# A change to a kernel

A Trainium2 kernel in Tile. Each change is traced through the code before it is run; then its result is given, and at the end why.

## The inputs

From the reference program:

~~~python
D_MODEL = 2048
BATCH = 1
SEQ = 256
DEPTH = 2
HEAD_DIM = 128
N_HEADS = D_MODEL // HEAD_DIM
MIX_WIDTH = N_HEADS * HEAD_DIM
A_HEADS = N_HEADS // 2
A_KV_HEADS = max(1, A_HEADS // 4)
A_GROUP = A_HEADS // A_KV_HEADS
A_Q = A_HEADS * HEAD_DIM
A_KV = A_KV_HEADS * HEAD_DIM
B_HEADS = N_HEADS - A_HEADS
B_QK_DIM = HEAD_DIM // 2
B_V_DIM = HEAD_DIM
B_QK2 = B_HEADS * 2 * B_QK_DIM
B_V = B_HEADS * B_V_DIM
GATE_EVEN = A_Q + B_V
IN_EVEN = A_Q + 2 * A_KV + 2 * B_QK2 + B_V + GATE_EVEN
C_HEADS = N_HEADS
C_WIDTH = C_HEADS * HEAD_DIM
C_PATTERNS = ((128, 1), (512, 4), (2048, 16))
IN_ODD = 4 * C_WIDTH
GRID_W = 64
ROPE_THETA = 10000.0
ROPE_PAIRS = HEAD_DIM // 4
Q_BLOCK = 128
NORM_EPS = 1e-6
SUBLN_EPS = 1e-5
NEG_INF = -1e30
kernel_name = 'hybrid_gqa_diff_dilated_encoder'
_drawn_inputs = setup_inputs
def setup_inputs(seed: int = 0) -> dict:
    key = jax.random.key(seed)
    ks = jax.random.split(key, 16)
    n_even = (DEPTH + 1) // 2
    n_odd = DEPTH // 2
    f32 = jnp.float32
    def gain(k, shape):
        return 1.0 + 0.02 * jax.random.normal(k, shape, f32)
    return {
        'x': jax.random.normal(ks[0], (BATCH, SEQ, D_MODEL), f32),
        'ln_even_g': gain(ks[1], (n_even, D_MODEL)),
        'w_in_even': jax.random.normal(ks[2], (n_even, D_MODEL, IN_EVEN), f32) * D_MODEL ** -0.5,
        'a_q_norm_g': gain(ks[3], (n_even, HEAD_DIM)),
        'a_k_norm_g': gain(ks[4], (n_even, HEAD_DIM)),
        'b_lambda_q1': 0.1 * jax.random.normal(ks[5], (n_even, B_QK_DIM), f32),
        'b_lambda_k1': 0.1 * jax.random.normal(ks[6], (n_even, B_QK_DIM), f32),
        'b_lambda_q2': 0.1 * jax.random.normal(ks[7], (n_even, B_QK_DIM), f32),
        'b_lambda_k2': 0.1 * jax.random.normal(ks[8], (n_even, B_QK_DIM), f32),
        'b_subln_g': gain(ks[9], (n_even, B_V_DIM)),
        'w_out_even': jax.random.normal(ks[10], (n_even, MIX_WIDTH, D_MODEL), f32) * MIX_WIDTH ** -0.5,
        'ln_odd_g': gain(ks[11], (n_odd, D_MODEL)),
        'w_in_odd': jax.random.normal(ks[12], (n_odd, D_MODEL, IN_ODD), f32) * D_MODEL ** -0.5,
        'w_out_odd': jax.random.normal(ks[13], (n_odd, C_WIDTH, D_MODEL), f32) * C_WIDTH ** -0.5,
        'final_norm_g': gain(ks[14], (D_MODEL,)),
    }
def setup_inputs(seed=0):
    import zlib
    import numpy as np
    out = dict(_drawn_inputs(seed))
    spreads = {}
    factors = {'ln_even_g': 4.059,
     'a_q_norm_g': 8.0,
     'a_k_norm_g': 8.0,
     'b_lambda_q1': 8.0,
     'b_lambda_q2': 2.794,
     'b_lambda_k2': 4.288,
     'b_subln_g': 7.581,
     'ln_odd_g': 8.0,
     'final_norm_g': 2.785}
    for name, (base, spread) in spreads.items():
        noise = np.random.default_rng([zlib.crc32(name.encode()), seed]).standard_normal(out[name].shape)
        drawn = base * np.exp(spread * noise) if base else spread * noise
        out[name] = __import__('jax').numpy.asarray(drawn.astype(out[name].dtype))
    for name, factor in factors.items():
        out[name] = (out[name] * factor).astype(out[name].dtype)
    return out
~~~

## The kernel

This version passes the check below.

~~~python
import math
from contextlib import ExitStack, nullcontext
import numpy as np
import concourse.bass as bass
import concourse.tile as tile
from concourse import mybir
from concourse.masks import make_identity
F32 = mybir.dt.float32
F32R = mybir.dt.float32r
AF = mybir.ActivationFunctionType
ALU = mybir.AluOpType
AX = mybir.AxisListType
PSUM = bass.MemoryType.PSUM
P = 128
D = 2048
S = 256
HD = 128
NK = D // P
NT = S // P
A_KV0 = 1024
B_Q0 = 1536
B_K0 = 2560
B_V0 = 3584
GATE_E = 4608
GRID_W = 64
ROPE_PAIRS = HD // 4
ROPE_THETA = 10000.0
C_PATTERNS = ((128, 1), (512, 4), (2048, 16))
NORM_EPS = 1e-6
SUBLN_EPS = 1e-5
NEG_INF = -1e30
WARM = 10
CHUNKS = ((0, 512), (512, 512), (1024, 512), (1536, 256), (1792, 256))
LAMBDA_INIT = 0.8 - 0.6 * math.exp(0.0)
def shape_constants():
    f = np.float32
    pos = np.arange(S)
    rows = (pos // GRID_W).astype(f)
    cols = (pos % GRID_W).astype(f)
    inv = (f(ROPE_THETA) ** (-np.arange(ROPE_PAIRS, dtype=f) / f(ROPE_PAIRS))).astype(f)
    ar, ac = rows[:, None] * inv[None], cols[:, None] * inv[None]
    cr, sr, cc, sc = np.cos(ar), np.sin(ar), np.cos(ac), np.sin(ac)
    ct = np.concatenate([cr, cr, cc, cc], 1).astype(f)
    st = np.concatenate([-sr, sr, -sc, sc], 1).astype(f)
    rope = np.stack([ct, st], 1).reshape(NT, P, 2, HD).transpose(1, 0, 2, 3)
    dist = np.abs(pos[:, None] - pos[None, :])
    count = np.zeros((S, S), np.int64)
    for window, dil in C_PATTERNS:
        half = window // (2 * dil)
        count += (dist % dil == 0) & (dist // dil <= half)
    mask = np.where(count > 0, np.log(np.maximum(count, 1)), NEG_INF).astype(f)
    geo = np.stack([dist.astype(f), mask], 0).reshape(2, NT, P, S).transpose(2, 0, 1, 3)
    return np.ascontiguousarray(rope), np.ascontiguousarray(geo)
def job_columns(name):
    if name == "even":
        cols = [(A_KV0, 512)]
        for g in range(4):
            c = g * 256
            cols += [(c, 256), (GATE_E + c, 256), (GATE_E + 1024 + c, 256), (B_Q0 + c, 256), (B_K0 + c, 256), (B_V0 + c, 256)]
        return cols
    if name == "odd":
        return [(i * D + g * 256, 256) for g in range(8) for i in (3, 0, 1, 2)]
    return list(CHUNKS)
def blocked(w, name):
    parts = []
    for c0, wd in job_columns(name):
        b = w[:, c0:c0 + wd].reshape(-1, 1024 // wd, P, wd).transpose(0, 2, 1, 3)
        parts.append(b.reshape(-1, P, 1024))
    return np.concatenate(parts, 0)
def block_index(name):
    where, n = {}, 0
    for c0, wd in job_columns(name):
        where[c0] = n
        n += D * wd // (P * 1024)
    return where
def trunk(ctx, tc, x, xt, w_even, w_oe, w_odd, w_oo, gain_cols, rows, final_g, rope_c, geo_c, out):
    nc = tc.nc
    x2 = x[0]
    out2 = out[0]
    w_even, w_oe, w_odd, w_oo = ((w, block_index(n)) for w, n in
                                 ((w_even, "even"), (w_oe, "out"), (w_odd, "odd"), (w_oo, "out")))
    const = ctx.enter_context(tc.tile_pool(name="const", bufs=1))
    keep = ctx.enter_context(tc.tile_pool(name="keep", bufs=1))
    wpool = ctx.enter_context(tc.tile_pool(name="wpool", bufs=3))
    acts = ctx.enter_context(tc.tile_pool(name="acts", bufs=16))
    heads = ctx.enter_context(tc.tile_pool(name="heads", bufs=2))
    work = ctx.enter_context(tc.tile_pool(name="work", bufs=2))
    small = ctx.enter_context(tc.tile_pool(name="small", bufs=4))
    acc = ctx.enter_context(tc.tile_pool(name="acc", bufs=4, space=PSUM))
    att = ctx.enter_context(tc.tile_pool(name="att", bufs=4, space=PSUM))
    V, A, G, T = nc.vector, nc.scalar, nc.gpsimd, nc.tensor
    def f(ap):
        return ap.bitcast(F32)
    tok = keep.tile([P, NT, D], F32, name="tok")
    gcol = const.tile([P, 2 * NK + 1], F32, name="gcol")
    A.dma_start(gcol, gain_cols)
    ones = const.tile([P, P], F32, name="ones")
    G.memset(ones, 1.0)
    ident = const.tile([P, P], F32, name="ident")
    make_identity(nc, ident)
    nhalf = const.tile([P, 8], F32, name="nhalf")
    G.memset(nhalf, -0.5)
    idle = att.tile([P, 512], F32, tag="att", name="idle")
    for _ in range(WARM):
        T.matmul(idle[:, :P], ones, ones, start=True, stop=True)
    loads, splits = [], []
    def wgroup(wb, c0, wd, kg, into=None, pieces=1):
        w, where = wb
        kn = 1024 // wd
        raw = wpool.tile([P, 1024], F32, tag="raw", name="raw")
        if into is None:
            hi = wpool.tile([P, kn, wd], F32R, tag="hi", name="hi")
            lo = wpool.tile([P, kn, wd], F32R, tag="lo", name="lo")
        else:
            hi, lo = into
        rv = raw.rearrange("p (k c) -> p k c", k=kn)
        n = kn // pieces
        for i in range(pieces):
            ks = slice(i * n, (i + 1) * n)
            cs = slice(i * n * wd, (i + 1) * n * wd)
            loads.append(nc.sync.dma_start(raw[:, cs], w[where[c0] + kg][:, cs]))
            with tc.high_priority():
                A.activation(hi[:, ks], rv[:, ks], AF.Copy)
                splits.append(V.tensor_sub(lo[:, ks], rv[:, ks], f(hi[:, ks])))
        return hi, lo
    def mm3(ps, ah, al, bh, bl, start, stop):
        T.matmul(ps, ah, bh, start=start, stop=False)
        T.matmul(ps, ah, bl, start=False, stop=False)
        T.matmul(ps, al, bh, start=False, stop=stop)
    def job_t(w, c0, wd, a, before=None):
        kn = 1024 // wd
        ps = [acc.tile([P, 512], F32, tag="acc", name=f"acc_t{t}")[:, :wd] for t in range(NT)]
        for kg in range(NK // kn):
            if before:
                before(kg)
            hi, lo = wgroup(w, c0, wd, kg, pieces=2 if before and kg == 0 and wd == 512 else 1)
            for t in range(NT):
                for kk in range(kn):
                    k = kg * kn + kk
                    ts = slice(t * P, (t + 1) * P)
                    mm3(ps[t], a[k][:, 0, ts], a[k][:, 1, ts], hi[:, kk], lo[:, kk], k == 0, k == NK - 1)
        return ps
    def job_e(w, c0, wd, a):
        kn = 1024 // wd
        ps = [acc.tile([P, 512], F32, tag="acc", name=f"acc_e{b}")[:, :S] for b in range(wd // P)]
        for kg in range(NK // kn):
            hi, lo = wgroup(w, c0, wd, kg)
            for b in range(wd // P):
                for kk in range(kn):
                    k = kg * kn + kk
                    bs = slice(b * P, (b + 1) * P)
                    mm3(ps[b], hi[:, kk, bs], lo[:, kk, bs], a[k][:, 0], a[k][:, 1], k == 0, k == NK - 1)
        return ps
    gsub = const.tile([P, 1], F32, name="gsub")
    V.tensor_scalar_mul(gsub, gcol[:, 2 * NK:2 * NK + 1], 1.0 - LAMBDA_INIT)
    UG = 4
    ug = [acts.tile([P, UG, 2, S], F32R, tag="u", name="u", bufs=NK // UG) for _ in range(NK // UG)]
    u = [ug[k // UG][:, k % UG] for k in range(NK)]
    def make_u(k, src, gain):
        A.activation(u[k][:, 0], src, AF.Copy, scale=gain)
        V.scalar_tensor_tensor(u[k][:, 1], src, gain, f(u[k][:, 0]), op0=ALU.mult, op1=ALU.subtract)
    def rsqrt_mean(ss, n, eps, width, tag="r"):
        r = small.tile([P, 8], F32, tag=tag, name=tag, bufs=2)[:, :width]
        V.tensor_scalar(r, ss, 1.0 / n, eps, op0=ALU.mult, op1=ALU.add)
        G.tensor_tensor(r, r, nhalf[:, :width], op=ALU.pow)
        return r
    def square_sum(part, src):
        sq = work.tile([P, 512], F32, tag="sq", name="sq", bufs=1)[:, :src.shape[-1]]
        A.activation(sq, src, AF.Square, accum_out=part)
    def token_stats(parts, scale):
        ss = small.tile([P, NT], F32, tag="ss", name="ss")
        V.reduce_sum(ss, parts, axis=AX.X)
        rstd = small.tile([P, NT], F32, tag="rstd", name="rstd", bufs=2)
        V.tensor_copy(rstd, rsqrt_mean(ss, D, NORM_EPS, NT))
        rs = small.tile([P, NT], F32, tag="rs", name="rs", bufs=2)
        V.tensor_scalar_mul(rs, rstd, scale)
        ps = att.tile([P, 512], F32, tag="att", name="bps")
        for t in range(NT):
            diag = work.tile([P, S], F32, tag="yf", name="diag")[:, :P]
            V.tensor_scalar_mul(diag, ident, rstd[:, t:t + 1])
            T.matmul(ps[:, t * P:(t + 1) * P], ones, diag, start=True, stop=True)
        bc = heads.tile([P, S], F32, tag="bc", name="bc", bufs=1)
        V.tensor_copy(bc, ps[:, :S])
        return rstd, rs, bc
    def split(hi, lo, src):
        A.activation(hi, src, AF.Copy)
        V.tensor_sub(lo, src, f(hi))
    def evac_q(ps, n=2):
        t = heads.tile([P, 2, 2, S], F32R, tag="q", name="q", bufs=2)
        for b in range(n):
            split(t[:, b, 0], t[:, b, 1], ps[b])
        return t
    def evac_k(ps, bc):
        t = heads.tile([P, 2, 2, S], F32R, tag="k", name="k", bufs=2)
        kf = work.tile([P, 2, S], F32, tag="kf", name="kf")
        for b in range(2):
            V.tensor_mul(kf[:, b], ps[b], bc)
        split(t[:, :, 0], t[:, :, 1], kf)
        return t
    def evac_q64(ps):
        t = heads.tile([P, 2, 2, S], F32R, tag="q", name="q", bufs=2)
        for b in range(2):
            for j in range(2):
                js, other = slice(64 * j, 64 * j + 64), slice(64 - 64 * j, 128 - 64 * j)
                A.activation(t[js, b, j], ps[b][js], AF.Copy)
                V.tensor_sub(t[other, b, j], ps[b][js], f(t[js, b, j]))
        return t
    def evac_k64(ps, bc):
        kh = heads.tile([P, 2, 2, S], F32R, tag="k", name="kh", bufs=2)
        kl = heads.tile([P, 2, 2, S], F32R, tag="k", name="kl", bufs=2)
        for j in range(2):
            js = slice(64 * j, 64 * j + 64)
            kd = work.tile([P, 2, S], F32, tag="kf", name="kd")
            for b in range(2):
                for i in range(2):
                    V.tensor_mul(kd[64 * i:64 * i + 64, b], ps[b][js], bc[js])
            split(kh[:, :, j], kl[:, :, j], kd)
        return kh, kl
    def evac_v(ps, rstd, c0=0, wd=256, tag="v"):
        v = heads.tile([P, NT, 2, 256], F32R, tag=tag, name=tag, bufs=1 if tag == "va" else 2)
        for t in range(NT):
            src = ps[t][:, c0:c0 + wd]
            A.activation(v[:, t, 0, :wd], src, AF.Copy, scale=rstd[:, t:t + 1])
            V.scalar_tensor_tensor(v[:, t, 1, :wd], src, rstd[:, t:t + 1], f(v[:, t, 0, :wd]), op0=ALU.mult, op1=ALU.subtract)
        return v
    def evac_gate(ps, bc):
        gt = heads.tile([P, 2, S], F32, tag="gate", name="gate", bufs=3)
        for b in range(2):
            V.tensor_mul(gt[:, b], ps[b], bc)
        e = work.tile([P, 2, S], F32, tag="e", name="e")
        A.activation(e, gt, AF.Exp, scale=-1.0)
        V.tensor_scalar_add(e, e, 1.0)
        for b in range(2):
            for c in range(0, S, S // 4):
                V.reciprocal(e[:, b, c:c + S // 4], e[:, b, c:c + S // 4])
        V.tensor_mul(gt, gt, e)
        return gt
    y = [None] * NK
    def bank():
        return att.tile([P, 512], F32, tag="att", name="bank")
    def scores(sp, qh, ql, kh, kl):
        for t in range(NT):
            ts = slice(t * P, (t + 1) * P)
            o = sp[:, t * S:(t + 1) * S]
            T.matmul(o, qh[:, ts], kh, start=t == 0, stop=False)
            T.matmul(o, qh[:, ts], kl, start=False, stop=False)
            T.matmul(o, ql[:, ts], kh, start=False, stop=t == NT - 1)
        return sp.rearrange("p (t k) -> p t k", t=NT)
    def softmax_parts(s, e):
        nm = small.tile([P, NT], F32, tag="nm", name="nm")
        V.tensor_reduce(nm, s, axis=AX.X, op=ALU.max, negate=True)
        den = small.tile([P, NT], F32, tag="den", name="den")
        for t in range(NT):
            A.activation(e[:, t], s[:, t], AF.Exp, bias=nm[:, t:t + 1], accum_out=den[:, t:t + 1])
        rden = small.tile([P, NT], F32, tag="rden", name="rden")
        V.reciprocal(rden, den)
        return rden
    def stile():
        return work.tile([P, 512], F32, tag="s", name="s", bufs=4).rearrange("p (t k) -> p t k", t=NT)
    def transposed(p, ps):
        for kt in range(NT):
            for t in range(NT):
                T.transpose(ps[:, kt * S + t * P:kt * S + (t + 1) * P], p[:, t, kt * P:(kt + 1) * P], ident)
        ph = heads.tile([P, NT, S], F32R, tag="ph", name="ph")
        pl = heads.tile([P, NT, S], F32R, tag="pl", name="pl")
        pv = ps.rearrange("p (t k) -> p t k", t=NT)
        split(ph, pl, pv)
        return ph, pl
    def finish_y(h, src, gate):
        yf = work.tile([P, S], F32, tag="yf", name="yf")
        V.tensor_mul(yf, src, gate)
        y[h] = acts.tile([P, 2, S], F32R, tag="y", name="y")
        split(y[h][:, 0], y[h][:, 1], yf)
    def weighted_v(h, p, v, vs, gate, ps):
        ph, pl = transposed(p, ps)
        o = ps[:, :S]
        for kt in range(NT):
            mm3(o, v[:, kt, 0, vs], v[:, kt, 1, vs], ph[:, kt], pl[:, kt], kt == 0, kt == NT - 1)
        finish_y(h, o, gate)
    def head_a(h, q, k, v, vs, gate):
        ps = bank()
        sp = scores(ps, q[:, 0], q[:, 1], k[:, 0], k[:, 1])
        p = stile()
        rden = softmax_parts(sp, p)
        for t in range(NT):
            V.tensor_scalar_mul(p[:, t], p[:, t], rden[:, t:t + 1])
        weighted_v(h, p, v, vs, gate, ps)
    def biased(sp, rs, bias):
        s = stile()
        for t in range(NT):
            V.scalar_tensor_tensor(s[:, t], sp[:, t], rs[:, t:t + 1], bias[:, t], op0=ALU.mult, op1=ALU.add)
        return s
    def alibi(slope, masked):
        b = work.tile([P, NT, S], F32, tag="bias", name="bias", bufs=2)
        G.tensor_scalar_mul(b, geo[:, 0], -slope)
        if masked:
            G.tensor_add(b, b, geo[:, 1])
        return b
    def head_b(h, i, q, kh, kl, v, vs, gate, rs):
        bias = alibi(2.0 ** -(i + 1), False)
        es, rd = [], []
        ps = [bank(), bank()]
        for j in range(2):
            for t in range(NT):
                o, qs = ps[j][:, t * S:(t + 1) * S], q[:, j, t * P:(t + 1) * P]
                T.matmul(o, qs, kh[:, j], start=t == 0, stop=False)
                T.matmul(o, qs, kl[:, j], start=False, stop=t == NT - 1)
            sp = ps[j].rearrange("p (t k) -> p t k", t=NT)
            s = biased(sp, rs, bias)
            rd.append(softmax_parts(s, s))
            es.append(s)
        V.tensor_scalar_mul(rd[1], rd[1], nlam[:, 0:1])
        p, e2 = es
        for t in range(NT):
            V.tensor_scalar_mul(p[:, t], p[:, t], rd[0][:, t:t + 1])
            V.scalar_tensor_tensor(p[:, t], e2[:, t], rd[1][:, t:t + 1], p[:, t], op0=ALU.mult, op1=ALU.add)
        ph, pl = transposed(p, ps[0])
        o = ps[1][:, :S]
        for kt in range(NT):
            mm3(o, v[:, kt, 0, vs], v[:, kt, 1, vs], ph[:, kt], pl[:, kt], kt == 0, kt == NT - 1)
        on = work.tile([P, S], F32, tag="on", name="on")
        A.copy(on, o)
        ss = small.tile([P, NT], F32, tag="ss", name="ss")
        ot, rb = ps[0][:, :S], ps[0][:, S:]
        for t in range(NT):
            ts = slice(t * P, (t + 1) * P)
            T.transpose(ot[:, ts], on[:, ts], ident)
            square_sum(ss[:, t:t + 1], ot[:, ts])
        r = rsqrt_mean(ss, HD, SUBLN_EPS, NT, "rb")
        for t in range(NT):
            T.transpose(rb[:, t * P:(t + 1) * P], r[:, t:t + 1].to_broadcast([P, P]), ident)
        V.scalar_tensor_tensor(on, on, gsub[:, 0:1], gate, op0=ALU.mult, op1=ALU.mult)
        finish_y(h, rb, on)
    def head_c(h, q, k, v, vs, gate, rs):
        bias = alibi(float(np.exp2(np.float32(-8.0 * (h + 1) / 16))), True)
        ps = bank()
        sp = scores(ps, q[:, 0], q[:, 1], k[:, 0], k[:, 1])
        p = biased(sp, rs, bias)
        rden = softmax_parts(p, p)
        for t in range(NT):
            V.tensor_scalar_mul(p[:, t], p[:, t], rden[:, t:t + 1])
        weighted_v(h, p, v, vs, gate, ps)
    parts = small.tile([P, NT, 4], F32, tag="parts", name="parts", bufs=1)
    def load_tok(i):
        t, cs = i // 2, slice(i % 2 * 1024, i % 2 * 1024 + 1024)
        with tc.issue_after(loads[-1].ins):
            nc.sync.dma_start(tok[:, t, cs], x2[t * P:(t + 1) * P, cs])
        for c in range(2):
            square_sum(parts[:, t, 2 * (i % 2) + c:2 * (i % 2) + c + 1], tok[:, t, cs.start + c * 512:cs.start + c * 512 + 512])
    def before(kg):
        xk = acts.tile([P, 2, S], F32, tag="y", name="xk")
        n = 1 if kg == 0 else 2
        for k in range(0, 2, n):
            with tc.issue_after(loads[-1].ins) if loads else nullcontext():
                nc.sync.dma_start(xk[:, k:k + n], xt[:, 2 * kg + k:2 * kg + k + n])
        for k in range(2):
            make_u(2 * kg + k, xk[:, k], gcol[:, 2 * kg + k:2 * kg + k + 1])
    ps_kv = job_t(w_even, A_KV0, 512, u, before)
    rope = work.tile([P, NT, 2, HD], F32, tag="e", name="rope")
    G.dma_start(rope, rope_c)
    geo = const.tile([P, 2, NT, S], F32, name="geo")
    G.dma_start(geo, geo_c)
    row = work.tile([P, 512], F32, tag="e", name="row")
    G.dma_start(row, rows.to_broadcast([P, 512]))
    hg = row[:, :256].rearrange("p (i e) -> p i e", i=2)
    lams = row[:, 256:].rearrange("p (i e) -> p i e", i=4)
    rq = const.tile([P, 2, NT, 2, HD], F32, name="rq")
    lp = small.tile([P, 2, 64], F32, tag="lp", name="lp", bufs=1)
    lsum = small.tile([P, 2], F32, tag="lsum", name="lsum", bufs=1)
    nlam = const.tile([P, 1], F32, name="nlam")
    with tc.issue_after(splits[-1].ins):
        for i in range(2):
            sc = 1.0 / math.sqrt(HD) if i == 0 else 1.0
            gs = hg[:, i].rearrange("p (s h e) -> p s h e", s=2, h=2)
            for t in range(NT):
                V.scalar_tensor_tensor(rq[:, i, t, 0], rope[:, t, 0], sc, hg[:, i], op0=ALU.mult, op1=ALU.mult)
                o4 = rq[:, i, t, 1].rearrange("p (s h e) -> p s h e", s=2, h=2)
                s4 = rope[:, t, 1].rearrange("p (s h e) -> p s h e", s=2, h=2)
                for hh in range(2):
                    V.scalar_tensor_tensor(o4[:, :, hh], s4[:, :, hh], sc, gs[:, :, 1 - hh], op0=ALU.mult, op1=ALU.mult)
            V.tensor_mul(lp[:, i], lams[:, 2 * i], lams[:, 2 * i + 1])
        V.reduce_sum(lsum, lp, axis=AX.X)
        A.activation(lsum, lsum, AF.Exp)
        V.tensor_scalar(nlam, lsum[:, 1:2], lsum[:, 0:1], -LAMBDA_INIT, op0=ALU.subtract, op1=ALU.add)
    def tok_heads(ps, i):
        z = work.tile([P, NT, 2 * HD], F32, tag="z", name="z")
        for t in range(NT):
            A.activation(z[:, t], ps[t][:, :2 * HD], AF.Copy, scale=rstd[:, t:t + 1])
        sq = work.tile([P, 512], F32, tag="sq", name="sq", bufs=1)
        A.activation(sq, z.rearrange("p t c -> p (t c)"), AF.Square)
        ss = small.tile([P, 4], F32, tag="ss4", name="ss4")
        V.reduce_sum(ss, sq.rearrange("p (n e) -> p n e", e=HD), axis=AX.X)
        r = rsqrt_mean(ss, HD, NORM_EPS, 4, "ra")
        z3 = z.rearrange("p t (n e) -> p (t n) e", n=2)
        V.tensor_mul(z3, z3, r.unsqueeze(2).to_broadcast([P, 4, HD]))
        t2 = work.tile([P, NT, 2 * HD], F32, tag="t2", name="t2", bufs=1)
        for t in range(NT):
            s5 = z[:, t].rearrange("p (n s h e) -> p n s h e", n=2, s=2, h=2)
            o5 = t2[:, t].rearrange("p (n s h e) -> p n s h e", n=2, s=2, h=2)
            tab = rq[:, i, t, 1].rearrange("p (s h e) -> p s h e", s=2, h=2)
            for hh in range(2):
                V.tensor_mul(o5[:, :, :, hh], s5[:, :, :, 1 - hh],
                             tab[:, :, hh].unsqueeze(1).to_broadcast([P, 2, 2, 32]))
        z4 = z.rearrange("p t (n e) -> p t n e", n=2)
        V.tensor_mul(z4, z4, rq[:, i, :, 0].unsqueeze(2).to_broadcast([P, NT, 2, HD]))
        V.tensor_add(z, z, t2)
        return z
    def pair_t(z, tag):
        ps = att.tile([P, 512], F32, tag="att", name="zt")
        for j in range(2):
            for t in range(NT):
                T.transpose(ps[:, j * S + t * P:j * S + (t + 1) * P], z[:, t, j * HD:(j + 1) * HD], ident)
        dst = heads.tile([P, 2, 2, S], F32R, tag=tag, name=tag, bufs=1 if tag == "ka" else 2)
        split(dst[:, :, 0], dst[:, :, 1], ps.rearrange("p (j k) -> p j k", j=2))
        return dst
    ps_q0 = job_t(w_even, 0, 256, u, load_tok)
    rstd, rs_b, bc = token_stats(parts, 1.0 / math.sqrt(64))
    v_a = evac_v(ps_kv, rstd, c0=256, tag="va")
    k_a = pair_t(tok_heads(ps_kv, 1), "ka")
    for g in range(4):
        half, c = g // 2, g * 256
        q = pair_t(tok_heads(job_t(w_even, c, 256, u) if g else ps_q0, 0), "q")
        gate = evac_gate(job_e(w_even, GATE_E + c, 256, u), bc)
        for j in range(2):
            head_a(2 * g + j, q[:, j], k_a[:, half], v_a, slice(half * HD, half * HD + HD), gate[:, j])
        gate = evac_gate(job_e(w_even, GATE_E + 1024 + c, 256, u), bc)
        q = evac_q64(job_e(w_even, B_Q0 + c, 256, u))
        kh, kl = evac_k64(job_e(w_even, B_K0 + c, 256, u), bc)
        v = evac_v(job_t(w_even, B_V0 + c, 256, u), rstd)
        for j in range(2):
            head_b(8 + 2 * g + j, 2 * g + j, q[:, j], kh[:, j], kl[:, j], v, slice(j * HD, j * HD + HD), gate[:, j], rs_b)
    y_even = list(y)
    un = [acts.tile([P, UG, 2, S], F32R, tag="u", name="u", bufs=NK // UG) for _ in range(NK // UG)]
    u = [un[k // UG][:, k % UG] for k in range(NK)]
    parts_o = small.tile([P, NT, 5], F32, tag="parts5", name="parts5", bufs=2)
    for i, (c0, wd) in enumerate(CHUNKS):
        ps = job_t(w_oe, c0, wd, y_even)
        cs = slice(c0, c0 + wd)
        for t in range(NT):
            V.tensor_add(tok[:, t, cs], tok[:, t, cs], ps[t])
        for k in range(c0 // P, (c0 + wd) // P):
            ps = att.tile([P, 512], F32, tag="att", name="xps")
            for t in range(NT):
                T.transpose(ps[:, t * P:(t + 1) * P], tok[:, t, k * P:(k + 1) * P], ident)
            make_u(k, ps[:, :S], gcol[:, NK + k:NK + k + 1])
        for t in range(NT):
            square_sum(parts_o[:, t, i:i + 1], tok[:, t, cs])
    stats = None
    for g in range(8):
        c = g * 256
        ps = job_e(w_odd, 3 * D + c, 256, u)
        if stats is None:
            stats = token_stats(parts_o, 1.0 / math.sqrt(HD))
        rstd, rs, bc = stats
        gate = evac_gate(ps, bc)
        q = evac_q(job_e(w_odd, c, 256, u))
        k = evac_k(job_e(w_odd, D + c, 256, u), bc)
        v = evac_v(job_t(w_odd, 2 * D + c, 256, u), rstd)
        for j in range(2):
            head_c(2 * g + j, q[:, j], k[:, j], v, slice(j * HD, j * HD + HD), gate[:, j], rs)
    parts = small.tile([P, NT, 5], F32, tag="parts5", name="parts5", bufs=2)
    gf = [work.tile([P, 512], F32, tag="s", name="gf", bufs=4) for _ in range(4)]
    for c in range(4):
        G.dma_start(gf[c], final_g[c * 512:(c + 1) * 512].unsqueeze(0).to_broadcast([P, 512]))
    def gfs(cs):
        return gf[cs.start // 512][:, cs.start % 512:cs.start % 512 + cs.stop - cs.start]
    def final_add(i, t, cs, ps, scaled=True):
        z = tok[:, t, cs]
        V.tensor_add(z, z, ps)
        square_sum(parts[:, t, i:i + 1], z)
        if scaled:
            V.tensor_mul(z, z, gfs(cs))
    for i, (c0, wd) in enumerate(CHUNKS[:4]):
        ps = job_t(w_oo, c0, wd, y)
        for t in range(NT):
            final_add(i, t, slice(c0, c0 + wd), ps[t])
    wl = [acts.tile([P, UG, 2, S], F32R, tag="u", name="u", bufs=NK // UG) for _ in range(NK // UG)]
    for kg in range(NK // UG):
        wgroup(w_oo, D - S, S, kg, into=(wl[kg][:, :, 0], wl[kg][:, :, 1]))
    for t in range(NT):
        ts = slice(t * P, (t + 1) * P)
        ps = acc.tile([P, 512], F32, tag="acc", name="acc_l")[:, :S]
        for k in range(NK):
            wk = wl[k // UG][:, k % UG]
            mm3(ps, y[k][:, 0, ts], y[k][:, 1, ts], wk[:, 0], wk[:, 1], k == 0, k == NK - 1)
        cs = slice(D - S, D)
        final_add(4, t, cs, ps, False)
        ms = small.tile([P, NT], F32, tag="ss", name="ms")[:, :1]
        V.reduce_sum(ms, parts[:, t, 0:4], axis=AX.X)
        V.tensor_scalar(ms, ms, 1.0 / D, NORM_EPS, op0=ALU.mult, op1=ALU.add)
        r = small.tile([P, 8], F32, tag="r", name="r", bufs=2)[:, :1]
        V.tensor_scalar(r, parts[:, t, 4:5], 1.0 / D, ms[:, 0:1], op0=ALU.mult, op1=ALU.add)
        G.tensor_tensor(r, r, nhalf[:, :1], op=ALU.pow)
        V.tensor_mul(tok[:, t, cs], tok[:, t, cs], gfs(cs))
        for c in range(4):
            z = tok[:, t, c * 512:(c + 1) * 512]
            if c == 1:
                A.activation(z, z, AF.Copy, scale=r[:, 0:1])
            else:
                V.tensor_scalar_mul(z, z, r[:, 0:1])
            nc.sync.dma_start(out2[ts, c * 512:(c + 1) * 512], z)
def kernel(**inputs):
    import concourse.bacc as bacc
    from concourse.bass_utils import run_bass_kernel_spmd
    nc = bacc.Bacc("TRN2", target_bir_lowering=False, num_devices=1)
    i = {n: np.asarray(a) for n, a in inputs.items()}
    rope, geo = shape_constants()
    given = [
        ("x", i["x"]),
        ("xt", i["x"][0].T.reshape(NK, P, S).transpose(1, 0, 2)),
        ("w_in_even", blocked(i["w_in_even"][0], "even")),
        ("w_out_even", blocked(i["w_out_even"][0], "out")),
        ("w_in_odd", blocked(i["w_in_odd"][0], "odd")),
        ("w_out_odd", blocked(i["w_out_odd"][0], "out")),
        ("gain_cols", np.concatenate([i[n].reshape(-1, P).T for n in ("ln_even_g", "ln_odd_g", "b_subln_g")], 1)),
        ("rows", np.concatenate([i[n] for n in ("a_q_norm_g", "a_k_norm_g", "b_lambda_q1", "b_lambda_k1",
                                                "b_lambda_q2", "b_lambda_k2")], 1)),
        ("final_norm_g", i["final_norm_g"]),
        ("rope", rope),
        ("geo", geo),
    ]
    arrays, args = {}, []
    for name, a in given:
        a = np.ascontiguousarray(a)
        arrays[f"in_{name}"] = a
        args.append(nc.dram_tensor(f"in_{name}", a.shape, mybir.dt.from_np(a.dtype), kind="ExternalInput").ap())
    out = nc.dram_tensor("out_0", (1, S, D), F32, kind="ExternalOutput").ap()
    with tile.TileContext(nc, schedule_with_timeline_sim=True) as tc, ExitStack() as ctx:
        trunk(ctx, tc, *args, out)
    r = run_bass_kernel_spmd(nc, [arrays], core_ids=[0])
    return r.results[0]["out_0"]
~~~

## The check

Each version is built for the chip and then run in the instruction-level simulator with its race detector on. The run must end, and the outputs must be finite and agree with the reference within bounds. A version can fail by a data race, a semaphore race, a deadlock, NaN or inf, wrong values, a read of memory that it has not written, or a refusal by the build. The simulator fills memory that was never written with NaN and refuses most reads of bytes that still belong to an earlier tile. Tile gives a tile its slot at its first write; tiles of one tag take their slots in the order in which the code first writes them, while other ready work may be reordered; a deadlock over slots is found when the kernel is built.

## Change 1, to the kernel above

~~~diff
--- before.py
+++ after.py
@@ -30,6 +30,7 @@
 SUBLN_EPS = 1e-5
 NEG_INF = -1e30
 WARM = 10
+SPLIT = 2
 CHUNKS = ((0, 512), (512, 512), (1024, 512), (1536, 256), (1792, 256))
 LAMBDA_INIT = 0.8 - 0.6 * math.exp(0.0)
 def shape_constants():
@@ -93,18 +94,19 @@
         return ap.bitcast(F32)
     tok = keep.tile([P, NT, D], F32, name="tok")
     gcol = const.tile([P, 2 * NK + 1], F32, name="gcol")
-    A.dma_start(gcol, gain_cols)
     ones = const.tile([P, P], F32, name="ones")
     G.memset(ones, 1.0)
     ident = const.tile([P, P], F32, name="ident")
     make_identity(nc, ident)
     nhalf = const.tile([P, 8], F32, name="nhalf")
     G.memset(nhalf, -0.5)
+    first = const.tile([P, 1], F32, name="first")
+    A.activation(first, ones[:, 0:1], AF.Exp)
     idle = att.tile([P, 512], F32, tag="att", name="idle")
     for _ in range(WARM):
         T.matmul(idle[:, :P], ones, ones, start=True, stop=True)
     loads, splits = [], []
-    def wgroup(wb, c0, wd, kg, into=None, pieces=1):
+    def wgroup(wb, c0, wd, kg, into=None, pieces=1, beside=None):
         w, where = wb
         kn = 1024 // wd
         raw = wpool.tile([P, 1024], F32, tag="raw", name="raw")
@@ -122,37 +124,48 @@
             with tc.high_priority():
                 A.activation(hi[:, ks], rv[:, ks], AF.Copy)
                 splits.append(V.tensor_sub(lo[:, ks], rv[:, ks], f(hi[:, ks])))
+            if beside:
+                beside(kg, i)
         return hi, lo
     def mm3(ps, ah, al, bh, bl, start, stop):
         T.matmul(ps, ah, bh, start=start, stop=False)
         T.matmul(ps, ah, bl, start=False, stop=False)
         T.matmul(ps, al, bh, start=False, stop=stop)
-    def job_t(w, c0, wd, a, before=None):
+    def job_t(w, c0, wd, a, beside=None, pieces=lambda kg: 1):
         kn = 1024 // wd
         ps = [acc.tile([P, 512], F32, tag="acc", name=f"acc_t{t}")[:, :wd] for t in range(NT)]
         for kg in range(NK // kn):
-            if before:
-                before(kg)
-            hi, lo = wgroup(w, c0, wd, kg, pieces=2 if before and kg == 0 and wd == 512 else 1)
+            hi, lo = wgroup(w, c0, wd, kg, pieces=pieces(kg), beside=beside)
             for t in range(NT):
                 for kk in range(kn):
                     k = kg * kn + kk
                     ts = slice(t * P, (t + 1) * P)
                     mm3(ps[t], a[k][:, 0, ts], a[k][:, 1, ts], hi[:, kk], lo[:, kk], k == 0, k == NK - 1)
         return ps
-    def job_e(w, c0, wd, a):
+    def job_e(w, c0, wd, a, wide=True):
         kn = 1024 // wd
-        ps = [acc.tile([P, 512], F32, tag="acc", name=f"acc_e{b}")[:, :S] for b in range(wd // P)]
+        ps = [acc.tile([P, 512], F32, tag="acc", name=f"acc_e{b}") for b in range(wd // P)]
         for kg in range(NK // kn):
             hi, lo = wgroup(w, c0, wd, kg)
             for b in range(wd // P):
                 for kk in range(kn):
                     k = kg * kn + kk
                     bs = slice(b * P, (b + 1) * P)
-                    mm3(ps[b], hi[:, kk, bs], lo[:, kk, bs], a[k][:, 0], a[k][:, 1], k == 0, k == NK - 1)
-        return ps
-    gsub = const.tile([P, 1], F32, name="gsub")
-    V.tensor_scalar_mul(gsub, gcol[:, 2 * NK:2 * NK + 1], 1.0 - LAMBDA_INIT)
+                    if wide:
+                        whole = (ps[b], hi[:, kk, bs], a[k].rearrange("p i s -> p (i s)"))
+                        half = (ps[b][:, :S], lo[:, kk, bs], a[k][:, 0])
+                        first, second = (whole, half) if k == 0 else (half, whole)
+                        T.matmul(*first, start=k == 0, stop=False)
+                        T.matmul(*second, start=False, stop=k == NK - 1)
+                    else:
+                        mm3(ps[b][:, :S], hi[:, kk, bs], lo[:, kk, bs], a[k][:, 0], a[k][:, 1], k == 0, k == NK - 1)
+        if not wide:
+            return [p[:, :S] for p in ps]
+        e = work.tile([P, 2, S], F32, tag="kf", name="sum")
+        for b in range(2):
+            A.activation(e[:, b], ps[b][:, S:], AF.Copy)
+            V.tensor_add(e[:, b], ps[b][:, :S], e[:, b])
+        return [e[:, b] for b in range(2)]
     UG = 4
     ug = [acts.tile([P, UG, 2, S], F32R, tag="u", name="u", bufs=NK // UG) for _ in range(NK // UG)]
     u = [ug[k // UG][:, k % UG] for k in range(NK)]
@@ -283,7 +296,7 @@
         p = stile()
         rden = softmax_parts(sp, p)
         for t in range(NT):
-            V.tensor_scalar_mul(p[:, t], p[:, t], rden[:, t:t + 1])
+            A.activation(p[:, t], p[:, t], AF.Copy, scale=rden[:, t:t + 1])
         weighted_v(h, p, v, vs, gate, ps)
     def biased(sp, rs, bias):
         s = stile()
@@ -312,7 +325,7 @@
         V.tensor_scalar_mul(rd[1], rd[1], nlam[:, 0:1])
         p, e2 = es
         for t in range(NT):
-            V.tensor_scalar_mul(p[:, t], p[:, t], rd[0][:, t:t + 1])
+            A.activation(p[:, t], p[:, t], AF.Copy, scale=rd[0][:, t:t + 1])
             V.scalar_tensor_tensor(p[:, t], e2[:, t], rd[1][:, t:t + 1], p[:, t], op0=ALU.mult, op1=ALU.add)
         ph, pl = transposed(p, ps[0])
         o = ps[1][:, :S]
@@ -338,30 +351,36 @@
         p = biased(sp, rs, bias)
         rden = softmax_parts(p, p)
         for t in range(NT):
-            V.tensor_scalar_mul(p[:, t], p[:, t], rden[:, t:t + 1])
+            A.activation(p[:, t], p[:, t], AF.Copy, scale=rden[:, t:t + 1])
         weighted_v(h, p, v, vs, gate, ps)
     parts = small.tile([P, NT, 4], F32, tag="parts", name="parts", bufs=1)
-    def load_tok(i):
+    def load_tok(i, _=0):
         t, cs = i // 2, slice(i % 2 * 1024, i % 2 * 1024 + 1024)
         with tc.issue_after(loads[-1].ins):
             nc.sync.dma_start(tok[:, t, cs], x2[t * P:(t + 1) * P, cs])
         for c in range(2):
             square_sum(parts[:, t, 2 * (i % 2) + c:2 * (i % 2) + c + 1], tok[:, t, cs.start + c * 512:cs.start + c * 512 + 512])
-    def before(kg):
-        xk = acts.tile([P, 2, S], F32, tag="y", name="xk")
-        n = 1 if kg == 0 else 2
-        for k in range(0, 2, n):
-            with tc.issue_after(loads[-1].ins) if loads else nullcontext():
-                nc.sync.dma_start(xk[:, k:k + n], xt[:, 2 * kg + k:2 * kg + k + n])
-        for k in range(2):
-            make_u(2 * kg + k, xk[:, k], gcol[:, 2 * kg + k:2 * kg + k + 1])
-    ps_kv = job_t(w_even, A_KV0, 512, u, before)
+    def load_xt(kg, i):
+        n = 2 // split_x(kg)
+        if i == 0:
+            xk[0] = acts.tile([P, 2, S], F32, tag="y", name="xk")
+        for k in range(i * n, i * n + n):
+            if k % n == 0:
+                with tc.issue_after(loads[-1].ins):
+                    nc.sync.dma_start(xk[0][:, k:k + n], xt[:, 2 * kg + k:2 * kg + k + n])
+                    if kg == 0 and k == 0:
+                        nc.sync.dma_start(gcol, gain_cols)
+            make_u(2 * kg + k, xk[0][:, k], gcol[:, 2 * kg + k:2 * kg + k + 1])
+        if i == 0 and 6 <= kg < 10:
+            load_tok(kg - 6)
+    xk = [None]
+    split_x = lambda kg: 2 if kg < SPLIT else 1
+    ps_kv = job_t(w_even, A_KV0, 512, u, load_xt, split_x)
+    gsub = const.tile([P, 1], F32, name="gsub")
+    V.tensor_scalar_mul(gsub, gcol[:, 2 * NK:2 * NK + 1], 1.0 - LAMBDA_INIT)
     rope = work.tile([P, NT, 2, HD], F32, tag="e", name="rope")
-    G.dma_start(rope, rope_c)
+    row = work.tile([P, 512], F32, tag="e", name="row")
     geo = const.tile([P, 2, NT, S], F32, name="geo")
-    G.dma_start(geo, geo_c)
-    row = work.tile([P, 512], F32, tag="e", name="row")
-    G.dma_start(row, rows.to_broadcast([P, 512]))
     hg = row[:, :256].rearrange("p (i e) -> p i e", i=2)
     lams = row[:, 256:].rearrange("p (i e) -> p i e", i=4)
     rq = const.tile([P, 2, NT, 2, HD], F32, name="rq")
@@ -413,19 +432,23 @@
         dst = heads.tile([P, 2, 2, S], F32R, tag=tag, name=tag, bufs=1 if tag == "ka" else 2)
         split(dst[:, :, 0], dst[:, :, 1], ps.rearrange("p (j k) -> p j k", j=2))
         return dst
-    ps_q0 = job_t(w_even, 0, 256, u, load_tok)
+    ps_q0 = job_t(w_even, 0, 256, u, lambda kg, i: load_tok(kg + 2) if kg + 2 < 4 else None)
+    with tc.issue_after(loads[-1].ins):
+        nc.sync.dma_start(rope, rope_c)
+        nc.sync.dma_start(row, rows.to_broadcast([P, 512]))
+        nc.sync.dma_start(geo, geo_c)
     rstd, rs_b, bc = token_stats(parts, 1.0 / math.sqrt(64))
     v_a = evac_v(ps_kv, rstd, c0=256, tag="va")
     k_a = pair_t(tok_heads(ps_kv, 1), "ka")
     for g in range(4):
         half, c = g // 2, g * 256
         q = pair_t(tok_heads(job_t(w_even, c, 256, u) if g else ps_q0, 0), "q")
-        gate = evac_gate(job_e(w_even, GATE_E + c, 256, u), bc)
+        gate = evac_gate(job_e(w_even, GATE_E + c, 256, u, False), bc)
         for j in range(2):
             head_a(2 * g + j, q[:, j], k_a[:, half], v_a, slice(half * HD, half * HD + HD), gate[:, j])
         gate = evac_gate(job_e(w_even, GATE_E + 1024 + c, 256, u), bc)
-        q = evac_q64(job_e(w_even, B_Q0 + c, 256, u))
-        kh, kl = evac_k64(job_e(w_even, B_K0 + c, 256, u), bc)
+        q = evac_q64(job_e(w_even, B_Q0 + c, 256, u, False))
+        kh, kl = evac_k64(job_e(w_even, B_K0 + c, 256, u, False), bc)
         v = evac_v(job_t(w_even, B_V0 + c, 256, u), rstd)
         for j in range(2):
             head_b(8 + 2 * g + j, 2 * g + j, q[:, j], kh[:, j], kl[:, j], v, slice(j * HD, j * HD + HD), gate[:, j], rs_b)
@@ -492,13 +515,13 @@
         V.tensor_scalar(r, parts[:, t, 4:5], 1.0 / D, ms[:, 0:1], op0=ALU.mult, op1=ALU.add)
         G.tensor_tensor(r, r, nhalf[:, :1], op=ALU.pow)
         V.tensor_mul(tok[:, t, cs], tok[:, t, cs], gfs(cs))
-        for c in range(4):
-            z = tok[:, t, c * 512:(c + 1) * 512]
-            if c == 1:
+        for c0, c1, eng in ((0, 256, V), (256, 768, A), (768, 1280, V), (1280, D, V)):
+            z = tok[:, t, c0:c1]
+            if eng is A:
                 A.activation(z, z, AF.Copy, scale=r[:, 0:1])
             else:
                 V.tensor_scalar_mul(z, z, r[:, 0:1])
-            nc.sync.dma_start(out2[ts, c * 512:(c + 1) * 512], z)
+            nc.sync.dma_start(out2[ts, c0:c1], z)
 def kernel(**inputs):
     import concourse.bacc as bacc
     from concourse.bass_utils import run_bass_kernel_spmd
~~~

### Trace

1. The diff, hunk by hunk.
- `SPLIT = 2` is a new constant.
- Setup: the early `A.dma_start(gcol, gain_cols)` is removed. A const tile `first` [P,1] and one Exp into it are added.
- `wgroup` gains `beside`, called once per piece. `job_t` loses `before` and gains `beside` and `pieces`.
- `job_e` gets a wide form: 512-column matmuls into an acc bank, then a sum in a `work` tile of tag `kf`. `gsub` moves.
- `head_a`, `head_b`, `head_c`: the first scaling of `p` moves from `V` to `A`.
- `before` becomes `load_xt`, which loads `xk` and `gcol` and calls `load_tok` for some kg.
- `rope`, `row`, `geo`: their three `G.dma_start` lines are removed. The tiles `rope` and `row` (tag `e`, bufs 2) and `geo` (const) are still created at the same place.
- After `ps_q0 = job_t(...)`, three `nc.sync.dma_start` lines fill `rope`, `row` and `geo`. Some `job_e` calls get `False`.
- The output is cut at 0, 256, 768, 1280, 2048.

2. `first` and `gcol`. `A.activation(first, ones[:, 0:1], AF.Exp)` reads `ones`, which `G.memset(ones, 1.0)` wrote above it. `gcol` is now first written inside `load_xt` at `kg == 0 and k == 0`, before the `make_u` call in the same trip. The moved `gsub` line stands after the whole `job_t`, so it also follows that write. Nothing between the old and new places reads `gcol`. Closed.

3. `load_xt`, by hand. For wd = 512, kn = 2 and kg runs 0 to 7.
- kg = 0: pieces 2, so n = 1. At i = 0 a new `xk`, k = 0 is loaded, then `gcol`, then `make_u(0)`. At i = 1, k = 1 is loaded, then `make_u(1)`.
- kg = 3: one piece, n = 2. k = 0 loads both columns, k = 1 only calls `make_u(7)`.
- kg = 7: `make_u(14)` and `make_u(15)`.
`loads[-1]` exists because `wgroup` appends before calling `beside`. The matmuls of each kg are written after `wgroup` returns, so u[2kg] and u[2kg+1] have been written by then. The names `xk` and `split_x` are bound before the call of `job_t`.

4. Does `load_tok` cover all four quarters exactly once? `6 <= kg < 10` gives kg = 6, 7, hence 0 and 1. In `ps_q0`, kn = 4 and kg = 0..3; the lambda passes kg+2 for kg = 0, 1, hence 2 and 3. All of `tok` and the eight columns of `parts` are written before `token_stats`. The counts agree.

5. Wide `job_e`. `a[k]` is [P,2,S], contiguous, so `"p i s -> p (i s)"` is 512 elements of F32R, and the output is 512 fp32, one 2 KiB bank.
- k = 0: `whole` has start and covers all 512 columns; `half` then adds to columns 0..255. By the Trainium skill's PSUM page the start clears the bank's bits and the write sets those of its columns, so the half accumulates.
- k = 7: half, then whole, both accumulating.
- k = 15: half, then whole with stop.
Columns 0..255 hold hi·a_hi + lo·a_hi and columns 256..511 hold hi·a_lo. The sum takes `ps[b][:, S:]` through `A`, then `V.tensor_add` with one PSUM input and one SBUF input. That is the same three products as `mm3`. The local `first` in `job_e` shadows the const tile only inside that function.

6. Could tag `kf` (bufs 2) block? In an odd group the sequence is gate sum, q sum, k sum, then `kf` of `evac_k`. Each sum is read by the evacuation immediately after it. When `kf` is written it coexists with the k sum: two live tiles, two slots. The q sum must be released first, and its readers, `split` in `evac_q`, precede the k job. In the even group the only wide job is the second gate; its sum is read in `evac_gate`, before `evac_k64` takes the tag. No cycle follows.

7. The scalings on `A` use `scale=rden[:, t:t + 1]`, a [P,1] pointer, which the ACTIVATE accepts. The value is the same product. In `head_b` the following `V.scalar_tensor_tensor` reads `p` after it, and Tile supplies the wait.

8. Output cuts: widths 256, 512, 512, 768 add to 2048 and join without gaps. The final `V.tensor_mul` over columns 1792..2047 is before the loop, and each store follows its scaling.

9. `rope` and `row`: who writes them before the first read? After the diff the lines stand in this order. First
`rope = work.tile([P, NT, 2, HD], F32, tag="e", name="rope")`
`row = work.tile([P, 512], F32, tag="e", name="row")`
which write nothing. Then `hg` and `lams` are views of `row`. Then the untouched block `with tc.issue_after(splits[-1].ins):` runs at once, being plain code and not inside a function. Its first trip, i = 0, t = 0, is
`V.scalar_tensor_tensor(rq[:, i, t, 0], rope[:, t, 0], sc, hg[:, i], ...)`
which reads `rope` and `row`. `V.tensor_mul(lp[:, i], lams[:, 2 * i], lams[:, 2 * i + 1])` reads `row` again.
The only writes are
`nc.sync.dma_start(rope, rope_c)`
`nc.sync.dma_start(row, rows.to_broadcast([P, 512]))`
and they come after `ps_q0 = job_t(...)`, which itself stands after the `def`s of `tok_heads` and `pair_t`, below the block.

10. Could the block perhaps have been moved too, or the order rescued by the scheduler? The diff has no hunk covering the `with` block: one hunk ends at `rq = const.tile(...)` and the next begins in `pair_t`. Between the two hunks the file is unchanged. Tile records dependences in the order the code is traced, so a later write of `rope` is a write after read, and it waits for the readers instead of feeding them. `tc.issue_after` orders the block behind the last split only. No earlier write of these tiles exists under any name, and tag `e` gets its first use with these two tiles, so the bytes hold nothing written for them. In addition, a tile gets its slot at its first write, and here the reads come before any such write.

11. `geo`: its readers are in `alibi`, called from `head_b` and `head_c` after the DMA. That one is in order.

12. Weighing. The reads of `rope` and `row` before any write occur on every schedule, in the first trip of the `rq` block. If the simulator were to let them through, `rq` and `nlam` would be NaN and reach the output, but the unwritten read is met first. Whether the builder itself rejects a read of a tile without a slot is not shown by the printed lines; it would be the same fault found sooner. All other changed places close. The forecast is a failure by a read of memory never written.

Verdict before the run: it reads memory that it has not written, or goes out of bounds (chance of passing: 3 in 100).

### Result

The version read memory that it had not written, or went out of bounds.

~~~text
RuntimeError: Attempt to read data for sbuf tensor rope_326 (id: 54) accessed memory that's uninitialized
~~~

## Trying a fix

Step 9 found this fault: `rope_326` (id 54) in the message is its `rope` tile, read uninitialized. `row` has the same slip. A repair must trace both fills before the `rq` block; raising `ps_q0` with them keeps the loads behind its weights on `nc.sync`.

~~~diff
--- before.py
+++ after.py
@@ -382,4 +382,9 @@
     row = work.tile([P, 512], F32, tag="e", name="row")
     geo = const.tile([P, 2, NT, S], F32, name="geo")
+    ps_q0 = job_t(w_even, 0, 256, u, lambda kg, i: load_tok(kg + 2) if kg + 2 < 4 else None)
+    with tc.issue_after(loads[-1].ins):
+        nc.sync.dma_start(rope, rope_c)
+        nc.sync.dma_start(row, rows.to_broadcast([P, 512]))
+        nc.sync.dma_start(geo, geo_c)
     hg = row[:, :256].rearrange("p (i e) -> p i e", i=2)
     lams = row[:, 256:].rearrange("p (i e) -> p i e", i=4)
@@ -433,9 +438,4 @@
         split(dst[:, :, 0], dst[:, :, 1], ps.rearrange("p (j k) -> p j k", j=2))
         return dst
-    ps_q0 = job_t(w_even, 0, 256, u, lambda kg, i: load_tok(kg + 2) if kg + 2 < 4 else None)
-    with tc.issue_after(loads[-1].ins):
-        nc.sync.dma_start(rope, rope_c)
-        nc.sync.dma_start(row, rows.to_broadcast([P, 512]))
-        nc.sync.dma_start(geo, geo_c)
     rstd, rs_b, bc = token_stats(parts, 1.0 / math.sqrt(64))
     v_a = evac_v(ps_kv, rstd, c0=256, tag="va")
~~~

The DMAs now precede every read of `rope` and `row`, so the reads wait for them. `splits[-1]` becomes the last split of `ps_q0`; its loads wait for nothing in the `rq` block, so no cycle forms. Tag `e` still holds two tiles until that block ends, and `acc` holds four banks as before. The remaining risk is a fault in the wide `job_e`, which the first run may not have reached; its sums and slots close by hand. Chance of passing: 88 in 100.

The patched version passed the check.

The pass confirms that `rope` and `row` are filled before they are read and that the wide `job_e` holds with them; it was not run on a chip. The patch cures the fault and keeps the DMAs on `nc.sync` behind the loads of `ps_q0`. It also orders the `rq` block's Vector work behind all the splits of `ps_q0`, since `splits[-1]` is now the last of those.

## Why change 1 failed

Outside run-time loops and `tile_critical` bodies a dependence follows traced order: a DMA traced after the readers of the bytes that it fills waits for them and cannot supply them. The rule decides here because the `rq` block is plain code, traced where it stands. Before the change, `G.dma_start(rope, rope_c)` and `G.dma_start(row, rows.to_broadcast([P, 512]))` above the block protected its reads.

A chip would be harmed too (not run): by the code, `rq` and `nlam` would be computed from whatever bytes lay in SBUF, and both feed the heads.

The trace in hindsight. The forecast was right. Step 9 decided it, and step 10 confirmed that no hunk moves the block; both hold. Step 12 left open whether the builder would refuse a tile read before its first write. The result settles that here: the version was built, and the read failed in the simulator.

To carry over. When a change moves the write that fills a tile to a later place, find every reader traced before that new place, in plain code or in a function called there, including readers in unchanged lines that the diff does not print. Outside run-time loops and `tile_critical` bodies, a write traced after a read of the same bytes of a tile waits for that read and never feeds it.
